# Placement of the scratch tile for squared residual chunks after the FFN sublayers

A Trainium2 kernel in raw Bass, reviewed for correctness before it was run.

## The reference

~~~python
import math
import jax, jax.numpy as jnp
from jax import lax
import numpy as np
D_MODEL = 1024
BATCH = 1
SEQ = 512
DEPTH = 2
N_MIXERS = 2
N_RET_LAYERS = (DEPTH + 1) // 2
N_DSA_LAYERS = DEPTH // 2
D_FF = 2816
RMS_EPS = 1e-6
RET_HEADS = 4
RET_DK = D_MODEL // RET_HEADS
RET_DV = 2 * RET_DK
RET_CHUNK = 128
ROT_BASE = 10000.0
RET_IN = 2 * RET_HEADS * RET_DK + 2 * RET_HEADS * RET_DV
DSA_HEADS = 8
DSA_HEAD_DIM = D_MODEL // DSA_HEADS
DSA_Q_RANK = 256
DSA_KV_RANK = 256
IDX_HEADS = 8
IDX_DIM = 64
TOPK_MAX = 256
Q_BLOCK = 128
DSA_IN = DSA_Q_RANK + DSA_KV_RANK + IDX_DIM + IDX_HEADS
kernel_name = 'hybrid_retention_dsa_macaron'
def rmsnorm(x, g):
    xf = x.astype(jnp.float32)
    y = xf * lax.rsqrt(jnp.mean(xf * xf, axis=-1, keepdims=True) + RMS_EPS)
    return (y * g.astype(jnp.float32)).astype(x.dtype)
def layernorm(x, g, b):
    xf = x.astype(jnp.float32)
    mu = jnp.mean(xf, axis=-1, keepdims=True)
    var = jnp.mean(jnp.square(xf - mu), axis=-1, keepdims=True)
    y = (xf - mu) * lax.rsqrt(var + RMS_EPS)
    return (y * g.astype(jnp.float32) + b.astype(jnp.float32)).astype(x.dtype)
def swiglu(h, w_in, w_out):
    gate, up = jnp.split(h @ w_in, 2, axis=-1)
    return (jax.nn.silu(gate) * up) @ w_out
def rotate_pairs(t, cos, sin):
    tp = t.astype(jnp.float32).reshape(t.shape[:-1] + (t.shape[-1] // 2, 2))
    t0, t1 = tp[..., 0], tp[..., 1]
    c = cos[None, :, None, :]
    s = sin[None, :, None, :]
    out = jnp.stack([t0 * c - t1 * s, t1 * c + t0 * s], axis=-1)
    return out.reshape(t.shape).astype(t.dtype)
def retention(h, w_in, w_out):
    B, S, _ = h.shape
    H, dk, dv, C = RET_HEADS, RET_DK, RET_DV, RET_CHUNK
    n_chunks = S // C
    q, k, v, g = jnp.split(h @ w_in, [H * dk, 2 * H * dk, 2 * H * dk + H * dv], axis=-1)
    q = q.reshape(B, S, H, dk)
    k = k.reshape(B, S, H, dk)
    v = v.reshape(B, S, H, dv)
    pos = jnp.arange(S, dtype=jnp.float32)
    freq = 1.0 / (ROT_BASE ** jnp.linspace(0.0, 1.0, dk // 2, dtype=jnp.float32))
    ang = pos[:, None] * freq[None, :]
    cos, sin = jnp.cos(ang), jnp.sin(ang)
    q = rotate_pairs(q, cos, sin)
    k = rotate_pairs(k, cos, sin) * (dk ** -0.5)
    log_gamma = jnp.log(1.0 - 2.0 ** (-5.0 - jnp.arange(H, dtype=jnp.float32)))
    idx = jnp.arange(C, dtype=jnp.float32)
    diff = idx[:, None] - idx[None, :]
    inner_decay = jnp.where(diff[None] >= 0, jnp.exp(jnp.maximum(diff, 0.0)[None] * log_gamma[:, None, None]), 0.0)
    q_decay = jnp.exp((idx[None, :] + 1.0) * log_gamma[:, None])
    k_decay = jnp.exp((C - 1.0 - idx[None, :]) * log_gamma[:, None])
    chunk_decay = jnp.exp(C * log_gamma)
    def to_chunks(t):
        return t.reshape(B, n_chunks, C, H, t.shape[-1]).transpose(1, 0, 3, 2, 4)
    def step(state, inp):
        qc, kc, vc = inp
        scores = jnp.einsum('bhid,bhjd->bhij', qc, kc) * inner_decay[None]
        inner = jnp.einsum('bhij,bhje->bhie', scores, vc)
        cross = jnp.einsum('bhid,bhde->bhie', qc, state) * q_decay[None, :, :, None]
        new_state = state * chunk_decay[None, :, None, None] + jnp.einsum(
            'bhjd,bhje->bhde', kc * k_decay[None, :, :, None], vc)
        return new_state, inner + cross
    state0 = jnp.zeros((B, H, dk, dv), jnp.float32)
    _, out = lax.scan(step, state0, (to_chunks(q), to_chunks(k), to_chunks(v)))
    out = out.transpose(1, 0, 3, 2, 4).reshape(B, S, H, dv).astype(jnp.float32)
    out = out * lax.rsqrt(jnp.mean(out * out, axis=-1, keepdims=True) + RMS_EPS)
    out = out.reshape(B, S, H * dv).astype(h.dtype)
    return (jax.nn.silu(g) * out) @ w_out
def dsa_attention(h, w_in, q_norm, kv_norm, w_uq, w_qidx, kidx_g, kidx_b, w_uk, w_uv, w_out):
    B, S, _ = h.shape
    H, dh, HI, DI = DSA_HEADS, DSA_HEAD_DIM, IDX_HEADS, IDX_DIM
    n_blocks = S // Q_BLOCK
    top_k = min(TOPK_MAX, S // 4)
    c_q, c_kv, k_idx, w_idx = jnp.split(
        h @ w_in, [DSA_Q_RANK, DSA_Q_RANK + DSA_KV_RANK, DSA_Q_RANK + DSA_KV_RANK + IDX_DIM], axis=-1)
    c_q = rmsnorm(c_q, q_norm)
    c_kv = rmsnorm(c_kv, kv_norm)
    k_idx = layernorm(k_idx, kidx_g, kidx_b)
    w_idx = w_idx * (HI ** -0.5)
    key_pos = jnp.arange(S)
    batch_ix = jnp.arange(B)[:, None, None]
    def block(args):
        blk, cq_b, w_b = args
        q_pos = blk * Q_BLOCK + jnp.arange(Q_BLOCK)
        q_idx = (cq_b @ w_qidx).reshape(B, Q_BLOCK, HI, DI)
        dots = jnp.einsum('bthd,bsd->btsh', q_idx, k_idx) * (DI ** -0.5)
        score = jnp.einsum('btsh,bth->bts', jax.nn.relu(dots), w_b).astype(jnp.float32)
        causal = key_pos[None, :] <= q_pos[:, None]
        score = jnp.where(causal[None], score, -jnp.inf)
        _, sel = lax.top_k(score, top_k)
        valid = sel <= q_pos[None, :, None]
        c_sel = c_kv[batch_ix, sel]
        q = (cq_b @ w_uq).reshape(B, Q_BLOCK, H, dh)
        q_lat = jnp.einsum('bthd,rhd->bthr', q, w_uk)
        logits = jnp.einsum('bthr,btkr->bthk', q_lat, c_sel).astype(jnp.float32) * (dh ** -0.5)
        logits = jnp.where(valid[:, :, None, :], logits, -jnp.inf)
        p = jax.nn.softmax(logits, axis=-1).astype(c_sel.dtype)
        o_lat = jnp.einsum('bthk,btkr->bthr', p, c_sel)
        o = jnp.einsum('bthr,rhd->bthd', o_lat, w_uv)
        return o.reshape(B, Q_BLOCK, H * dh)
    cq_blocks = c_q.reshape(B, n_blocks, Q_BLOCK, DSA_Q_RANK).transpose(1, 0, 2, 3)
    w_blocks = w_idx.reshape(B, n_blocks, Q_BLOCK, HI).transpose(1, 0, 2, 3)
    out = lax.map(block, (jnp.arange(n_blocks), cq_blocks, w_blocks))
    out = out.transpose(1, 0, 2, 3).reshape(B, S, H * dh)
    return out @ w_out
def setup_inputs(seed: int = 0) -> dict:
    key = jax.random.key(seed)
    ks = iter(jax.random.split(key, 32))
    def w(shape, fan_in):
        return jax.random.normal(next(ks), shape, jnp.float32) * (fan_in ** -0.5)
    def gain(shape):
        return 1.0 + 0.02 * jax.random.normal(next(ks), shape, jnp.float32)
    NR, ND = N_RET_LAYERS, N_DSA_LAYERS
    return {
        'x': jax.random.normal(next(ks), (BATCH, SEQ, D_MODEL), jnp.float32),
        'norm_ffn1': gain((DEPTH, D_MODEL)),
        'w_ffn1_in': w((DEPTH, D_MODEL, 2 * D_FF), D_MODEL),
        'w_ffn1_out': w((DEPTH, D_FF, D_MODEL), D_FF),
        'norm_mix': gain((DEPTH, D_MODEL)),
        'norm_ffn2': gain((DEPTH, D_MODEL)),
        'w_ffn2_in': w((DEPTH, D_MODEL, 2 * D_FF), D_MODEL),
        'w_ffn2_out': w((DEPTH, D_FF, D_MODEL), D_FF),
        'ret_w_in': w((NR, D_MODEL, RET_IN), D_MODEL),
        'ret_w_out': w((NR, RET_HEADS * RET_DV, D_MODEL), RET_HEADS * RET_DV),
        'dsa_w_in': w((ND, D_MODEL, DSA_IN), D_MODEL),
        'dsa_q_norm': gain((ND, DSA_Q_RANK)),
        'dsa_kv_norm': gain((ND, DSA_KV_RANK)),
        'dsa_w_uq': w((ND, DSA_Q_RANK, DSA_HEADS * DSA_HEAD_DIM), DSA_Q_RANK),
        'dsa_w_qidx': w((ND, DSA_Q_RANK, IDX_HEADS * IDX_DIM), DSA_Q_RANK),
        'dsa_kidx_g': gain((ND, IDX_DIM)),
        'dsa_kidx_b': 0.02 * jax.random.normal(next(ks), (ND, IDX_DIM), jnp.float32),
        'dsa_w_uk': w((ND, DSA_KV_RANK, DSA_HEADS, DSA_HEAD_DIM), DSA_KV_RANK),
        'dsa_w_uv': w((ND, DSA_KV_RANK, DSA_HEADS, DSA_HEAD_DIM), DSA_KV_RANK),
        'dsa_w_out': w((ND, DSA_HEADS * DSA_HEAD_DIM, D_MODEL), DSA_HEADS * DSA_HEAD_DIM),
        'final_norm': gain((D_MODEL,)),
    }
def reference(x, norm_ffn1, w_ffn1_in, w_ffn1_out, norm_mix, norm_ffn2, w_ffn2_in, w_ffn2_out,
              ret_w_in, ret_w_out, dsa_w_in, dsa_q_norm, dsa_kv_norm, dsa_w_uq, dsa_w_qidx,
              dsa_kidx_g, dsa_kidx_b, dsa_w_uk, dsa_w_uv, dsa_w_out, final_norm):
    for layer in range(DEPTH):
        x = x + 0.5 * swiglu(rmsnorm(x, norm_ffn1[layer]), w_ffn1_in[layer], w_ffn1_out[layer])
        h = rmsnorm(x, norm_mix[layer])
        j = layer // N_MIXERS
        if layer % N_MIXERS == 0:
            x = x + retention(h, ret_w_in[j], ret_w_out[j])
        else:
            x = x + dsa_attention(h, dsa_w_in[j], dsa_q_norm[j], dsa_kv_norm[j], dsa_w_uq[j],
                                  dsa_w_qidx[j], dsa_kidx_g[j], dsa_kidx_b[j], dsa_w_uk[j],
                                  dsa_w_uv[j], dsa_w_out[j])
        x = x + 0.5 * swiglu(rmsnorm(x, norm_ffn2[layer]), w_ffn2_in[layer], w_ffn2_out[layer])
    return rmsnorm(x, final_norm)
_drawn_inputs = setup_inputs
def setup_inputs(seed=0):
    import zlib
    import numpy as np
    out = dict(_drawn_inputs(seed))
    spreads = {}
    factors = {'norm_ffn1': 3.043,
     'norm_ffn2': 4.071,
     'dsa_q_norm': 5.059,
     'dsa_kv_norm': 8.0,
     'dsa_kidx_g': 5.427,
     'dsa_kidx_b': 5.04,
     'final_norm': 2.95}
    for name, (base, spread) in spreads.items():
        noise = np.random.default_rng([zlib.crc32(name.encode()), seed]).standard_normal(out[name].shape)
        drawn = base * np.exp(spread * noise) if base else spread * noise
        out[name] = __import__('jax').numpy.asarray(drawn.astype(out[name].dtype))
    for name, factor in factors.items():
        out[name] = (out[name] * factor).astype(out[name].dtype)
    return out
~~~

## The kernel before

This version failed with a data race:

~~~text
RaceCondition: Single-core race (core 0)
WRITE(rot_sin_156) without proper synchronization with prior op READ(ffn_square_196) which is Pool instruction #55, but this WRITE is only synchronized with Pool instructions through #40. The current op is SDMA packets on HWDGE queue of SP (qSPDynamicHW) engines 0,1,2,3,4,5,6,7,8,9,10,11,12,13,14,15 (#52 on engine 0).
Prior Instruction I-746 :  PL TensorTensor wait:S[squares_done]>=R[Pool_tmp_743] out=[dt.float32@square_sum_93_set:[[512, 128], [1, 512]]] in=[dt.float32@square_sum_93_set:[[512, 128], [1, 512]], dt.float32@ffn_square_196_set:[[512, 128], [1, 512]]] op=AluOpType.add  update:S[squares_done]++1
Current Instruction I-287 :  SP DMACopy out=[dt.float32@rot_sin_156_set:[[512, 128], [1, 512]]] in=[dt.float32@rotary_in_set+65536:[[512, 128], [1, 512]]] queue=qSPDynamicHW mode=Copy oob_is_err=True cce_op=AluOpType.bypass single_packet=False ant_dge_precooked=True  update:S[rotary_loaded]+=16
~~~

Parts that the change does not touch are left out, as marked.

~~~python
from contextlib import ExitStack
import numpy as np
import concourse.bass as bass
from concourse import mybir
P = 128
D_MODEL, SEQ, D_FF = 1024, 512, 2816
EPS = 1e-6
CHUNKS = D_MODEL // P
BLOCKS = SEQ // P
FF_TILES = D_FF // P
RET_HEADS, RET_DK, RET_DV = 4, 256, 512
ROT_BASE = 10000.0
RET_TILES = RET_HEADS * RET_DV // P
V_TILES = RET_DV // P
HEADS, HEAD_DIM = 8, 128
RANK = 256
IDX_HEADS, IDX_DIM = 8, 64
IDX_COLS = IDX_DIM + IDX_HEADS
TOP_K = min(256, SEQ // 4)
MASKED, TAKEN = -3.0e38, -3.4e38
UNSELECTED = -1.0e37
UNIT = 2048
HALF_TILES = FF_TILES // 2
OUT_UNIT = HALF_TILES * P
FFN_OUT_UNITS = 2 * CHUNKS
RET_HEAD_UNITS = 6
RET_IN_UNITS, RET_OUT_UNITS = RET_HEADS * RET_HEAD_UNITS, CHUNKS
DSA_OUT_UNITS = 4
DSA_SIZES = [UNIT, CHUNKS * IDX_COLS, UNIT // 2, UNIT // 2, RANK // P * IDX_HEADS * IDX_DIM] \
    + [UNIT] * (3 + DSA_OUT_UNITS)
DSA_UNITS = len(DSA_SIZES)
assert DSA_UNITS % 2 == 0
SUBLAYERS = ("ffn", "ret", "ffn", "ffn", "dsa", "ffn")
UNITS_OF = {"ffn": FFN_OUT_UNITS, "ret": RET_IN_UNITS + RET_OUT_UNITS, "dsa": DSA_UNITS}
FIRST_UNIT = [sum(UNITS_OF[k] for k in SUBLAYERS[:s]) for s in range(len(SUBLAYERS) + 1)]
TILES_OF = {"ffn": FF_TILES, "ret": RET_TILES, "dsa": 0}
FIRST_TILE = [sum(TILES_OF[k] for k in SUBLAYERS[:s]) for s in range(len(SUBLAYERS) + 1)]
STATS = []
for _s, _kind in enumerate(SUBLAYERS):
    STATS.append(("norm", _s))
    if _kind == "ret":
        STATS += [("head", h) for h in range(RET_HEADS)]
STATS.append(("norm", len(SUBLAYERS)))
POOL_CHUNKS = CHUNKS // 2
HALF_CHUNKS, HALF_SEQ = CHUNKS // 2, SEQ // 2
GROUP_TILES = 4
GROUPS = FF_TILES // GROUP_TILES
REST = list(range(GROUPS * GROUP_TILES, FF_TILES))
PRODUCTS = ("x11w11", "S1T1", "S2T2", "x12w21", "S3T3", "S4w22", "x22T4")
N_PRODUCTS = len(PRODUCTS)
QUADS = ("w11", "w12", "w22", "w21")
REST_PARTS = CHUNKS // 2
PARTS = REST_PARTS + 2 * N_PRODUCTS * GROUPS
PART = 2 * 4 * P
TURNED = 2 + 4 * GROUPS
OUT_SLOTS = 4
OUT_BANKS = (4, 5, 0, 1, 4, 5, 4, 5)
GATED_ORDER = [8, 9, 10, 0, 1, 2, 3, 4, 5, 6, 7, 11, 12, 13, 14, 15, 20, 21, 16, 17, 18, 19]
FP32, FP32R = mybir.dt.float32, mybir.dt.float32r
ALU = mybir.AluOpType
ACT = mybir.ActivationFunctionType
def stat_count(which):
    return STATS.index(which) + 1
def broadcast_count(which):
    return len([w for w in STATS[:stat_count(which)]
                if w[0] == "head" or w[1] == len(SUBLAYERS) or SUBLAYERS[w[1]] == "ret"])
def square_ops(which):
    if which == ("norm", 0):
        return 2 + 2 * POOL_CHUNKS
    if which == ("norm", len(SUBLAYERS)):
        return 1 + 2 * (CHUNKS - 1)
    return {"norm": 1 + 2 * CHUNKS, "head": V_TILES - 1}[which[0]]
def squares_before(which):
    return sum(square_ops(w) for w in STATS[:STATS.index(which)])
def hybrid_trunk_kernel(nc, x_in, w_ffn_in, w_ffn_out, w_ret_in, w_ret_out, w_dsa, w_dsa_idx,
                        gains_in, rotary_in, decay_in, out):
    with ExitStack() as ctx:
        build(nc, ctx, x_in, w_ffn_in, w_ffn_out, w_ret_in, w_ret_out, w_dsa, w_dsa_idx,
              gains_in, rotary_in, decay_in, out)
def build(nc, ctx, x_in, w_ffn_in, w_ffn_out, w_ret_in, w_ret_out, w_dsa, w_dsa_idx,
          gains_in, rotary_in, decay_in, out):
    LINE = 128
    base = (nc.sbuf_base + 63) // 64 * 64
    def at(name, offset, width, dtype=FP32):
        return nc.alloc_sbuf_tensor_at(name, [P, width], dtype, offset=offset)
    def row(name, offset, widths, dtype=FP32):
        tensors = []
        for n, width in enumerate(widths):
            tensors.append(at(f"{name}{n}", offset, width, dtype))
            offset += 4 * width
        return tensors
    GAINS = 7 * CHUNKS + 6
    gains = at("gains", base, GAINS)
    minus_gains = at("minus_gains", base + 256, GAINS)
    minus_half = at("minus_half", base + 512, 16)
    mean_sq = at("mean_sq", base + 576, BLOCKS)
    r_col = at("r_col", base + 608, BLOCKS)
    head_r_col = at("head_r_col", base + 640, BLOCKS)
    small_end = base + 672
    x_at = (small_end + LINE - 1) // LINE * LINE
    chunk = 4 * SEQ
    x_res = at("x_res", x_at, CHUNKS * SEQ)
    xn_hi = at("xn_hi", x_at + CHUNKS * chunk, CHUNKS * SEQ, FP32R)
    xn_lo = at("xn_lo", x_at + 2 * CHUNKS * chunk, CHUNKS * SEQ, FP32R)
    sums_at = x_at + 3 * CHUNKS * chunk
    SUM = HALF_CHUNKS * HALF_SEQ
    s_raw = [at(f"s_raw{n}", sums_at + 8 * SUM * n + 4 * SUM, SUM) for n in range(4)]
    s_lo = [at(f"s_lo{n}", sums_at + 8 * SUM * n + 4 * SUM, SUM, FP32R) for n in range(4)]
    s_hi = [at(f"s_hi{n}", sums_at + 8 * SUM * n, SUM, FP32R) for n in range(4)]
    gated_at = sums_at + 4 * 8 * SUM
    gated_raw = at("gated_raw", gated_at, FF_TILES * SEQ)
    gated_lo = at("gated_lo", gated_at, FF_TILES * SEQ, FP32R)
    room = gated_at + FF_TILES * chunk
    quad = [at(f"quad_{name}", room + 8192 * n, UNIT) for n, name in enumerate(QUADS)]
    part_at = [room + 4 * 8192 + 8192 * n for n in (2, 3, 1, 0)]
    part_hi = [at(f"part_hi{n}", part_at[n], PART, FP32R) for n in range(4)]
    part_lo = [at(f"part_lo{n}", part_at[n] + 4 * PART, PART, FP32R) for n in range(4)]
    post = room + 8 * 8192
    p1, u2, v, p5 = [[at(f"{name}_{t}", post + 4096 * n + chunk * t, SEQ) for t in range(2)]
                      for n, name in enumerate(("p1", "u2", "v", "p5"))]
    rest_gated = at("rest_gated", post + 4096, BLOCKS * 2 * P)
    square_sum = at("square_sum", post + 16384, SEQ)
    identity = at("identity", post + 16384 + chunk, P)
    ones = at("ones", post + 16384 + chunk + 4 * P, P)
    rest_at = {0: post, 2: post, 3: gated_at, 5: room}
    rest_raw = {s: at(f"rest_raw{s}", a, 2 * UNIT) for s, a in rest_at.items()}
    hi_at = [part_at[2] + chunk * n for n in range(4)] + [part_at[3] + chunk * n for n in range(4)] \
        + [room + chunk * n for n in range(FF_TILES - 8)]
    gated_hi = [at(f"gated_hi{n}", a, SEQ, FP32R) for n, a in enumerate(hi_at)]
    out_slot_at = [sums_at, sums_at + 8 * OUT_UNIT, part_at[0], part_at[0] + 8 * OUT_UNIT]
    out_raw = [at(f"out_raw{n}", a, OUT_UNIT) for n, a in enumerate(out_slot_at)]
    out_lo = [at(f"out_lo{n}", a, OUT_UNIT, FP32R) for n, a in enumerate(out_slot_at)]
    out_hi = [at(f"out_hi{n}", a + 4 * OUT_UNIT, OUT_UNIT, FP32R) for n, a in enumerate(out_slot_at)]
    w_raw = row("w_raw", sums_at, [UNIT] * 2)
    w_hi = row("w_hi", sums_at + 2 * 4 * UNIT, [UNIT] * 2, FP32R)
    w_lo = row("w_lo", gated_at, [UNIT] * 2, FP32R)
    first_temp = at("first_temp", gated_at + 16 * chunk, 4 * SEQ)
    sum_part = at("sum_part", gated_at + 12 * chunk, HALF_CHUNKS * HALF_SEQ)
    last_temp = at("last_temp", sums_at, SEQ)
    last_diagonal = at("last_diagonal", sums_at + chunk, SEQ)
    top = gated_at + 2 * 4 * UNIT
    def place(name, width, dtype=FP32):
        nonlocal top
        t = at(name, top, width, dtype)
        top += (4 * width + 31) // 32 * 32
        return t
    ret_hi = place("ret_hi", RET_TILES * SEQ, FP32R)
    ret_lo = place("ret_lo", RET_TILES * SEQ, FP32R)
    assert top <= part_at[3] + 4 * PART
    q_rot = place("q_rot", 2 * SEQ)
    k_rot = place("k_rot", 2 * SEQ)
    v_tok = place("v_tok", BLOCKS * RET_DV)
    from_key = [sum(SEQ - P * i for i in range(j)) for j in range(BLOCKS + 1)]
    to_query = [sum(P * (i + 1) for i in range(b)) for b in range(BLOCKS + 1)]
    scores = place("scores", from_key[BLOCKS])
    r_head = place("r_head", SEQ)
    ret_square = place("ret_square", SEQ)
    ret_temp = place("ret_temp", 4 * SEQ)
    ret_r_norm = place("ret_r_norm", SEQ)
    ret_diagonal = place("ret_diagonal", SEQ)
    rot_cos = place("rot_cos", SEQ)
    rot_sin = place("rot_sin", SEQ)
    decay = place("decay", SEQ)
    assert top <= post + 16384
    top = arena = gated_at + 2 * 4 * UNIT
    q_heads = place("q_heads", HEADS * SEQ)
    o_hi = nc.alloc_sbuf_tensor_at("o_hi", [P, HEADS * SEQ], FP32R, offset=arena)
    k_heads = place("k_heads", HEADS * SEQ)
    v_at = top
    v_heads = place("v_heads", BLOCKS * D_MODEL)
    latents = nc.alloc_sbuf_tensor_at("latents", [P, 2 * BLOCKS * RANK], FP32, offset=v_at)
    o_lo = nc.alloc_sbuf_tensor_at("o_lo", [P, HEADS * SEQ], FP32R, offset=top)
    latent_hi = [place(f"latent_hi{n}", SEQ, FP32R) for n in range(4)]
    latent_lo = [place(f"latent_lo{n}", SEQ, FP32R) for n in range(4)]
    k_idx = place("k_idx", SEQ)
    q_idx = place("q_idx", IDX_HEADS * IDX_DIM // P * SEQ)
    idx_scores = place("idx_scores", to_query[BLOCKS])
    select_bias = place("select_bias", to_query[BLOCKS])
    probs_t = [place(f"probs_t{n}", SEQ) for n in range(3)]
    k_tok = place("k_tok", BLOCKS * IDX_DIM)
    k_twice = place("k_twice", BLOCKS * P)
    idx_w = place("idx_w", BLOCKS * IDX_HEADS)
    k_mean = place("k_mean", BLOCKS)
    sum_sq = place("sum_sq", 3 * BLOCKS)
    mean_sq3 = place("mean_sq3", 3 * BLOCKS)
    r_col3 = place("r_col3", 3 * BLOCKS)
    best8 = [place(f"best8_{n}", 8) for n in range(2)]
    minus_max = place("minus_max", 4)
    row_sum = place("row_sum", 4)
    row_inv = place("row_inv", 4)
    dsa_temp = place("dsa_temp", 4 * SEQ)
    dsa_r_norm = place("dsa_r_norm", SEQ)
    dsa_square = place("dsa_square", SEQ)
    dsa_diagonal = place("dsa_diagonal", SEQ)
    assert top <= post + 16384
    squares_at = {-1: at("first_square", gated_at + 8 * chunk, SEQ),
                  "ffn": at("ffn_square", post + 16384 - 2 * chunk, SEQ),
                  "ret": ret_square, "dsa": dsa_square}
    bank = [ctx.enter_context(nc.psum_tensor(f"bank{n}", [P, SEQ], FP32)) for n in range(8)]
    def sem(name):
        return ctx.enter_context(nc.semaphore(name))
    x_loaded = [sem(f"x_loaded{n}") for n in range(CHUNKS // 2)]
    gains_loaded, rotary_loaded = sem("gains_loaded"), sem("rotary_loaded")
    x_squared, x_squares_added = sem("x_squared"), sem("x_squares_added")
    decay_loaded, decay_reloaded = sem("decay_loaded"), sem("decay_reloaded")
    raw_loaded = [sem(f"raw_loaded{n}") for n in range(2)]
    w_hi_made, w_lo_made = sem("w_hi_made"), sem("w_lo_made")
    unit_done = sem("unit_done")
    half_done = sem("half_done")
    x_updated = sem("x_updated")
    xn_hi_made, xn_lo_made = sem("xn_hi_made"), sem("xn_lo_made")
    squares_done = sem("squares_done")
    stat_done = sem("stat_done")
    mean_done = sem("mean_done")
    r_col_done = sem("r_col_done")
    diagonal_done = sem("diagonal_done")
    broadcast_done = sem("broadcast_done")
    r_ready = sem("r_ready")
    temp_filled = sem("temp_filled")
    silu_done = sem("silu_done")
    gated_done = sem("gated_done")
    gated_hi_made, gated_lo_made = sem("gated_hi_made"), sem("gated_lo_made")
    vector_step = sem("vector_step")
    qk_rotated = sem("qk_rotated")
    v_scaled = sem("v_scaled")
    scores_done, scores_decayed = sem("scores_done"), sem("scores_decayed")
    ret_out_done = sem("ret_out_done")
    ret_squared = sem("ret_squared")
    consts_made = sem("consts_made")
    latents_copied, latents_squared, latents_scaled = (
        sem("latents_copied"), sem("latents_squared"), sem("latents_scaled"))
    k_copied, k_centred, k_squared, k_scaled = (
        sem("k_copied"), sem("k_centred"), sem("k_squared"), sem("k_scaled"))
    mean3_done, r_col3_done = sem("mean3_done"), sem("r_col3_done")
    latents_turned, k_turned = sem("latents_turned"), sem("k_turned")
    latent_hi_made, latent_lo_made, k_idx_made = (
        sem("latent_hi_made"), sem("latent_lo_made"), sem("k_idx_made"))
    q_idx_done, q_idx_copied = sem("q_idx_done"), sem("q_idx_copied")
    dots_done, relu_done, weighted = sem("dots_done"), sem("relu_done"), sem("weighted")
    causal_done, bias_made = sem("causal_done"), sem("bias_made")
    proj_done, proj_copied = sem("proj_done"), sem("proj_copied")
    logits_done, max_done, exp_done, probs_done = (
        sem("logits_done"), sem("max_done"), sem("exp_done"), sem("probs_done"))
    idx_copied, idx_turned = sem("idx_copied"), sem("idx_turned")
    probs_turned, probs_t_copied = sem("probs_turned"), sem("probs_t_copied")
    o_done, o_hi_made, o_lo_made = sem("o_done"), sem("o_hi_made"), sem("o_lo_made")
    quad_loaded = [sem(f"quad_{name}_loaded") for name in QUADS]
    rest_loaded = [sem(f"rest_loaded{n}") for n in range(REST_PARTS)]
    out_loaded = [sem(f"out_loaded{n}") for n in range(OUT_SLOTS)]
    minus_gains_made = sem("minus_gains_made")
    sums_made = sem("sums_made")
    part_hi_made, part_lo_made, part_used = sem("part_hi_made"), sem("part_lo_made"), sem("part_used")
    x22_scaled = sem("x22_scaled")
    s_made, s_hi_made, s_lo_made = sem("s_made"), sem("s_hi_made"), sem("s_lo_made")
    rest_gate_made, rest_gated_made = sem("rest_gate_made"), sem("rest_gated_made")
    p1_copied, p5_copied, u2_made, u3_made = (
        sem("p1_copied"), sem("p5_copied"), sem("u2_made"), sem("u3_made"))
    v_made, up1_made, up2_made = sem("v_made"), sem("up1_made"), sem("up2_made")
    gate1_summed, gate1_made, gate2_summed, gate2_made = (
        sem("gate1_summed"), sem("gate1_made"), sem("gate2_summed"), sem("gate2_made"))
    gated1_made, gated2_made = sem("gated1_made"), sem("gated2_made")
    gated_turned, gated_stored = sem("gated_turned"), sem("gated_stored")
    last_squared, final_diagonal_done = sem("last_squared"), sem("final_diagonal_done")
    y_done = sem("y_done")
    stored = sem("stored")
    block = ctx.enter_context(nc.Block())
    STAT_BANK = 7
    DSA_BLOCKS = range(TOP_K // P, BLOCKS)
    DOTS = [(b, hh) for b in DSA_BLOCKS for hh in range(IDX_HEADS)]
    DOT_BANKS = (4, 5, 6, 7)
    PROJ_BANKS = (0, 1, 4, 5)
    STEPS = [(b, h) for b in range(BLOCKS) for h in range(HEADS)]
    ROUND_STEPS = range(8, 21)
    EARLY_ROUNDS = TOP_K // 8 - len(ROUND_STEPS)
    POOL_SPLITS = (DSA_UNITS - DSA_OUT_UNITS - 2, DSA_UNITS - DSA_OUT_UNITS + 2)
    FIRST_LOGITS, FIRST_COPIED = (3 * 8 - 2, 3 * 8 - 1), 3 * 8 - 4
    Q_IDX_TILES = IDX_HEADS * IDX_DIM // P
    def first_rounds(c):
        return IDX_HEADS < c < len(DOTS)
    def cols(t, i, width=SEQ):
        return t[:, bass.ts(i, width)]
    def tile(t, i):
        return t[:, i * P:(i + 1) * P]
    def stage_of(u):
        return max(s for s in range(len(SUBLAYERS)) if FIRST_UNIT[s] <= u)
    def unit_size(u):
        s = stage_of(u)
        if SUBLAYERS[s] == "ffn":
            return OUT_UNIT
        return DSA_SIZES[u - FIRST_UNIT[s]] if SUBLAYERS[s] == "dsa" else UNIT
    def unit_bufs(u):
        s = stage_of(u)
        if SUBLAYERS[s] == "ffn":
            n = (u - FIRST_UNIT[s]) % OUT_SLOTS
            return out_raw[n], out_hi[n], out_lo[n]
        return w_raw[u % 2], w_hi[u % 2], w_lo[u % 2]
    def out_unit(n):
        return (n % 2, n // 2) if n < 4 else (n // 2, n % 2)
    def ffn_of(s):
        return SUBLAYERS[:s].count("ffn")
    def unit_loads(u):
        s = stage_of(u)
        n = u - FIRST_UNIT[s]
        if SUBLAYERS[s] == "ffn":
            return out_loaded[n % OUT_SLOTS], 16 * (FFN_OUT_UNITS // OUT_SLOTS * ffn_of(s) + n // OUT_SLOTS + 1)
        before = sum(UNITS_OF[k] for k in SUBLAYERS[:s] if k != "ffn")
        return raw_loaded[n % 2], 16 * (before // 2 + n // 2 + 1)
    def w_space_free(engine, u):
        s = stage_of(u)
        n = u - FIRST_UNIT[s]
        if SUBLAYERS[s] != "ffn" and n < 2:
            engine.wait_ge(unit_done, FIRST_UNIT[s] - 1)
    def part_slot(h):
        return (2, 3, 0, 1)[h] if h < REST_PARTS else (h - REST_PARTS) % 4
    def part_of(g, i, half):
        return REST_PARTS + 2 * (N_PRODUCTS * g + i) + half
    def part_before(h):
        return max(m for m in range(h) if part_slot(m) == part_slot(h))
    def parts_through(f, g, i):
        return PARTS * f + part_of(g, i, 1) + 1
    def quad_half(n, half):
        return quad[n][:, :].rearrange("p (t c) -> p t c", t=4)[:, :, 2 * P * half:2 * P * (half + 1)]
    def rest_part(s, h):
        return rest_raw[s][:, :].rearrange("p (t c) -> p t c", t=4)[:, :, 2 * P * h:2 * P * (h + 1)]
    def in_four(t):
        return t[:, :].rearrange("p (t c) -> p t c", t=4)
    def stat_bank(which):
        name, n = which
        return 0 if name == "norm" and n < len(SUBLAYERS) and SUBLAYERS[n] == "ffn" else STAT_BANK
    def rest_of(t):
        return cols(rest_gated, t, 2 * P).rearrange("p (n c) -> p n c", n=2)
    def gain(norm, k):
        return gains[:, bass.ds(norm * CHUNKS + k, 1)]
    def squares_of(e):
        return cols((q_rot, k_rot)[e // 2], e % 2)
    def latent_bank(n):
        return bank[(5, 6, 2, 3)[n]]
    def scores_of(b):
        return idx_scores[:, to_query[b]:to_query[b + 1]]
    def step_bufs(i):
        keys = P * (STEPS[i][0] + 1)
        return (keys, bank[(2, 0, 1)[i % 3]][:, :keys], cols(dsa_temp, i % 4)[:, :keys],
                bank[3 + i % 2][:, :keys], probs_t[i % 3][:, :keys], slice(i % 4, i % 4 + 1))
    def four_heads(t, q):
        part = t[:, :].rearrange("p (h t) -> p h t", h=HEADS)
        return part[:, 4 * (q % 2):4 * (q % 2) + 4, P * (q // 2):P * (q // 2 + 1)]
    def results_bank(q):
        return bank[5 + q % 3]
    @block.sync
    def _(sp):
        def load(u, source, pair=0):
            if u >= 2:
                sp.wait_ge(w_lo_made, u - 1 + 2 * pair)
            sp.dma_start(w_raw[u % 2][:, :source.shape[-1]], source).then_inc(raw_loaded[u % 2], 16)
        def load_first(u, source):
            sp.wait_ge(unit_done, FIRST_UNIT[stage_of(u)] - 2)
            sp.dma_start(w_raw[u % 2][:, :source.shape[-1]], source).then_inc(raw_loaded[u % 2], 16)
        def load_rest(s, h):
            f = ffn_of(s)
            source = w_ffn_in[f * FF_TILES + REST[0]:f * FF_TILES + REST[1] + 1].rearrange(
                "u p (a c) -> p u a c", a=2)[:, :, :, 2 * P * h:2 * P * (h + 1)]
            to = rest_raw[s][:, :].rearrange("p (u a c) -> p u a c", u=2, a=2)
            to = to[:, :, :, 2 * P * h:2 * P * (h + 1)]
            for n in range(2):
                sp.dma_start(to[:, n], source[:, n]).then_inc(rest_loaded[h], 16)
        def load_quad(s, g, n):
            f = ffn_of(s)
            at = {"w11": 0, "w21": 1, "w12": 2, "w22": 3}[QUADS[n]] * HALF_CHUNKS * P
            first = f * FF_TILES + GROUP_TILES * g
            source = w_ffn_in[first:first + GROUP_TILES].rearrange("u p c -> p u c")
            sp.dma_start(in_four(quad[n]), source[:, :, at:at + HALF_CHUNKS * P]).then_inc(quad_loaded[n], 16)
        for s, kind in enumerate(SUBLAYERS):
            u0 = FIRST_UNIT[s]
            if kind == "ffn":
                f = ffn_of(s)
                parts = PARTS * f
                if s == 0:
                    sp.dma_start(gains[:, :], gains_in).then_inc(gains_loaded, 16)
                elif SUBLAYERS[s - 1] == "ffn":
                    sp.wait_ge(unit_done, u0 - 1)
                elif SUBLAYERS[s - 1] == "ret":
                    sp.wait_ge(gated_lo_made, FIRST_TILE[s])
                else:
                    sp.wait_ge(o_lo_made, len(STEPS) // 4)
                for h in range(REST_PARTS):
                    load_rest(s, h)
                    if s == 0:
                        sp.dma_start(x_res[:, 2 * h * SEQ:(2 * h + 2) * SEQ],
                                     x_in[:, 2 * h * SEQ:(2 * h + 2) * SEQ]).then_inc(x_loaded[h], 16)
                if s > 0:
                    sp.wait_ge(unit_done, u0)
                if rest_at[s] == room:
                    sp.wait_ge(part_lo_made, parts + REST_PARTS)
                for g in range(GROUPS):
                    if g > 0:
                        sp.wait_ge(sums_made, 8 * (GROUPS * f + g))
                    load_quad(s, g, 0)
# ... lines 398 to 444 left out
    def _(pool):
# ... lines 446 to 452 left out
        def sum_norm_squares(s, chunk_ready, square):
            before = squares_before(("norm", s))
            nc.gpsimd.memset(square_sum[:, :], 0.0).then_inc(squares_done, 1)
            def chunk(k):
                chunk_ready(k)
                pool.wait_ge(squares_done, 2 * k + (before + 1))
# ... lines 459 to 463 left out
            if s == 0:
                for k in range(POOL_CHUNKS):
                    chunk(k)
                pool.wait_ge(x_squares_added, 2)
                pool.wait_ge(squares_done, before + 1 + 2 * POOL_CHUNKS)
                nc.gpsimd.tensor_tensor(square_sum[:, :], square_sum[:, :], cols(first_temp, 0), ALU.add)\
                    .then_inc(squares_done, 1)
            else:
                with pool.Fori(0, CHUNKS - int(s == len(SUBLAYERS))) as k:
                    chunk(k)
        def inverse_rms(which, to):
            pool.wait_ge(mean_done, stat_count(which))
# ... lines 476 to 478 left out
        for s, kind in enumerate(SUBLAYERS):
            u0 = FIRST_UNIT[s]
            inverse_rms(("norm", s), r_col)
            if kind == "ret":
                for h in range(RET_HEADS):
# ... lines 484 to 495 left out
                    inverse_rms(("head", h), head_r_col)
            if kind == "ffn":
                f = ffn_of(s)
                for g in range(GROUPS):
# ... lines 500 to 511 left out
            if kind == "dsa":
# ... lines 513 to 536 left out
                for u in range(u0 + POOL_SPLITS[0] + 1, u0 + POOL_SPLITS[1]):
                    split_unit(u)
            if kind == "ffn":
                pool.wait_ge(gated_turned, TURNED * (ffn_of(s) + 1))
            sum_norm_squares(s + 1, lambda k: pool.wait_ge(x_updated, k + (CHUNKS * s + 1)), squares_at[kind])
        inverse_rms(("norm", len(SUBLAYERS)), r_col)
    @block.scalar
    def _(act):
        copy = ACT.Copy
        def split_unit(u, pair=0):
# ... lines 547 to 550 left out
            act.wait_ge(loaded, count + 16 * pair)
            if n >= 2 and SUBLAYERS[stage_of(u)] != "ffn":
                act.wait_ge(unit_done, u - 1 + 2 * pair)
            nc.scalar.activation(hi[:, :size], raw[:, :size], copy).then_inc(w_hi_made, 1)
# ... lines 555 to 588 left out
        for s, kind in enumerate(SUBLAYERS):
            u0, tile0 = FIRST_UNIT[s], FIRST_TILE[s]
            last = s == len(SUBLAYERS) - 1
            if kind == "ffn":
                f = ffn_of(s)
                after_ffn = s > 0 and SUBLAYERS[s - 1] == "ffn"
                turned0, sums0 = TURNED * f, 8 * GROUPS * f
                if s > 0:
# ... lines 597 to 716 left out
                for d in range(CHUNKS):
                    for n in (2 * d + 2, 2 * d + 3):
                        if d > 1 and n < FFN_OUT_UNITS:
                            split_unit(u0 + n)
                        elif n >= FFN_OUT_UNITS and not last:
                            if SUBLAYERS[s + 1] == "ffn":
                                rest(s + 1, n - FFN_OUT_UNITS)
                            elif n == FFN_OUT_UNITS:
                                split_unit(u0 + n)
                    if not last:
                        residual(s, d)
                if not last and SUBLAYERS[s + 1] != "ffn":
                    split_unit(u0 + FFN_OUT_UNITS + 1)
            elif kind == "ret":
# ... lines 731 to 883 left out
    def _(dve):
# ... lines 885 to 941 left out
        for s, kind in enumerate(SUBLAYERS):
            u0, tile0 = FIRST_UNIT[s], FIRST_TILE[s]
            last = s == len(SUBLAYERS) - 1
            if kind == "ret":
                mean_square(("norm", s), D_MODEL)
                spread(("norm", s), r_col)
            if kind == "ffn":
                f = ffn_of(s)
                after_ffn = s > 0 and SUBLAYERS[s - 1] == "ffn"
                def minus_gain(k):
                    return minus_gains[:, bass.ds(s * CHUNKS + k, 1)]
# ... lines 953 to 1129 left out
                for d in range(CHUNKS):
# ... lines 1131 to 1133 left out
                    elif d == CHUNKS - 1 and not last:
                        if SUBLAYERS[s + 1] == "ffn":
                            rest(s + 1, 0)
                            rest(s + 1, 1)
# ... lines 1138 to 1143 left out
                    if 1 < d < CHUNKS - 1:
                        split_unit(u0 + n + 1)
                    elif d == CHUNKS - 1 and not last and SUBLAYERS[s + 1] != "ffn":
                        split_unit(u0 + n + 1)
            elif kind == "ret":
# ... lines 1149 to 1396 left out
    def _(pe):
# ... lines 1398 to 1430 left out
        for s, kind in enumerate(SUBLAYERS):
            u0, tile0 = FIRST_UNIT[s], FIRST_TILE[s]
            norm = ("norm", s)
            if kind == "ffn":
                f = ffn_of(s)
                parts0 = PARTS * f
# ... lines 1437 to 1779 left out
def laid_out(a):
# ... lines 1781 to 1818 left out
    norms += [by_partition(np.tile(f32[n][0], 2)) for n in ("dsa_kidx_g", "dsa_kidx_b")]
# ... lines 1820 to 1832 left out
def kernel(**inputs):
# ... lines 1834 to 1837 left out
    args = {k: nc.dram_tensor(k, v.shape, mybir.dt.from_np(v.dtype), kind="ExternalInput").ap()
            for k, v in arrays.items()}
    out = nc.dram_tensor("out", (P, CHUNKS, SEQ), FP32, kind="ExternalOutput").ap()
# ... lines 1841 to 1844 left out
~~~

## The change

After each FFN sublayer, Pool squares every updated chunk of the residual (before the final norm, all but the last) into a one-chunk scratch and adds it to `square_sum` for the next norm. The scratch shares memory with buffers of the FFN post-processing area and of the following sublayer. The change moves it from `post + 16384 - 2 * chunk` to `post + 3 * chunk`. There it lies clear of the rotary and decay tables, which the SP queue loads while Pool is still summing, and clear of the output-weight slots still in use.

~~~diff
--- before.py
+++ after.py
@@ -193,9 +193,9 @@
     dsa_square = place("dsa_square", SEQ)
     dsa_diagonal = place("dsa_diagonal", SEQ)
     assert top <= post + 16384
     squares_at = {-1: at("first_square", gated_at + 8 * chunk, SEQ),
-                  "ffn": at("ffn_square", post + 16384 - 2 * chunk, SEQ),
+                  "ffn": at("ffn_square", post + 3 * chunk, SEQ),
                   "ret": ret_square, "dsa": dsa_square}
     bank = [ctx.enter_context(nc.psum_tensor(f"bank{n}", [P, SEQ], FP32)) for n in range(8)]
     def sem(name):
         return ctx.enter_context(nc.semaphore(name))
~~~

## The check

The check is the build for the chip, then a run in the instruction-level simulator with its race detector on. The run must end, and the outputs must be finite and agree with the reference within bounds. The ways it can end:

A. it passes
B. a data race: two accesses to the same memory (SBUF, PSUM or DRAM) that nothing orders, a PSUM bank conflict among them
C. a semaphore race: a wait that different increments can meet, or an increment or clear that is not ordered with a wait and can change what the wait sees
D. deadlock or hang: instructions wait on each other for ever, whether the build finds the cycle, the simulator stops, or the run times out
E. NaN or inf turns up in an output or on the way
F. wrong values: finite, but they differ from the reference by more than the check allows
G. a read of memory that was never written or still holds another tile's data, or an access out of bounds
H. the build refuses the kernel: no space, an operand or instruction that the hardware rules do not allow, or a check of the builder such as low-precision accumulation
I. the chip stops the program with an error

## The review, before the run

Addresses below are in chunks of 2048 bytes from `gated_at`. `room` is 22, `post` is 54 and the arena ends at 62.

**The reported race.** The retention tiles start at 8 and run as follows:
- `ret_hi` and `ret_lo` end at 40, `v_tok` at 48, `scores` at 50.5.
- `ret_square` is 51.5–52.5 and `ret_temp` 52.5–56.5.
- `ret_r_norm` is 56.5–57.5 and `ret_diagonal` 57.5–58.5.
- `rot_cos` is 58.5–59.5, `rot_sin` 59.5–60.5 and `decay` 60.5–61.5.

The old `ffn_square` was 60–61, under both `rot_sin` and `decay`. The new one is 57–58 and touches none of the three tables loaded by DMA. The reported pair is gone, and so is the `decay` pair that would have followed it.

**Output-weight slots, in flight during the squares.** Slot 3 starts at `part_at[0] + 8 * OUT_UNIT`, which is 46 + 5.5 = 51.5, and ends at 57. The new tile begins exactly there, so PE reads and refills of that slot do not meet it.

**Retention after stage 0.** The tile overlaps `ret_r_norm` and `ret_diagonal`. `spread(("norm", s), r_col)` needs `r_col`, which Pool makes after `pool.wait_ge(mean_done, ...)`. That mean needs the complete `square_sum`. Both overlapping writes therefore follow the last Pool read through a chain of semaphores.

**Same FFN stage.** The tile covers `u2_1` (57–58) and the second half of `rest_gated` (56–58). Before squaring, Pool executes `pool.wait_ge(gated_turned, TURNED * (ffn_of(s) + 1))`. TURNED is 2 + 4·5 = 22, covering the rest tiles and all five groups. `u2` feeds the up and gate sums, these feed the gated products, and PE transposes those. The last use of `u2_1` should precede that count.

**FFN to FFN (stages 2 to 3).** The next `rest_raw` is at `gated_at` (0–8), so it is clear. The next write at 57–58 should be the rest gate. Its SiLU needs the input already scaled by `r_col`, hence after the squares. Group 0's `u2` comes after the rest products.

**`rest_raw` at `post` (54–62).** Stage 0 consumes it long before the squares. Stage 2 loads it only after `sp.wait_ge(gated_lo_made, FIRST_TILE[s])`, when the stage 0 squares are long finished.

**DSA after stage 3: least trust.** Small tiles end at 54.75, so `dsa_temp` is 54.75–58.75. The new scratch lies under its slots 2 (56.75–57.75) and 3 (57.75–58.75). The old place met only `dsa_square` and `dsa_diagonal`.
- If anything filled `dsa_temp` with `x` times gain as chunks arrive, it would race with Pool.
- The visible use is `step_bufs`, for attention, which is far after `r_col`.
- `broadcast_count` leaves DSA out, so its input needs no broadcast factor. Hi and lo can be made directly from `x_res` and the gain, with no temporary.
- The writers themselves are in parts not shown, so this is an inference.

**Final norm.** `last_temp` and `last_diagonal` are at `sums_at`, clear of the tile.

**Semaphore counts.** These are unchanged: one memset plus 2·8 operations is 17 per ordinary norm, which matches `square_ops`. The final norm has 1 + 2·7. The visible wait before each chunk's operations, `2 * k + (before + 1)`, agrees. The Trainium skill's GPSIMD Engine Reference says consecutive Pool instructions are no barrier between cores. Here each core reads only its own partitions, and the waits stand as well.

**Space, shape, dtype, numerics.** The width stays at SEQ fp32, the address is aligned and inside the arena, and no arithmetic changes. Each square is written before it is added, so no stale data is read.

The remaining doubt is that the earlier run stopped at the first retention boundary. Later stages of this layout are not shown to have run.

Chances: A 64%, B 21%, C 2%, D 4%, E 1%, F 5%, G 1%, H 1%, I 1%.

Forecast: A.

## The result

The version passed the check. It also gave the right result on a Trainium2 chip.

## Why

The change moves one tile and touches no instruction order, so two things decide: which neighbours the tile now overlaps, and whether those overlaps are ordered. Below, one unit is `chunk` = 2048 bytes counted from `gated_at`. Then `room` is 22, `post` is 54 and `square_sum` starts at 62.

**The reported pair.** The retention tiles place `rot_cos` at 58.5–59.5, `rot_sin` at 59.5–60.5 and `decay` at 60.5–61.5. The old tile, `post + 16384 - 2 * chunk`, was 60–61. Pool read it while SP's load of `rot_sin` was ordered only behind earlier Pool instructions, which is the pair the earlier run printed. The new tile, `post + 3 * chunk`, is 57–58 and shares no byte with the three tables. The missing order between the load and the squares is therefore no longer needed.

**The gap is narrow.** Output slot 3 starts at `part_at[0] + 8 * OUT_UNIT`, which is 46 + 5.5 = 51.5, and its raw/low and high halves end at 57. The squares run while the output chunks are still being finished. Between that slot and `rot_cos` only 57–58.5 is free, for a tile one unit wide.
- `post + 2 * chunk` would put the tile at 56–57, inside slot 3.
- `post + 4 * chunk` would put it at 58–59, over `rot_cos`.

Neither placement was run.

**Overlap with the retention norm.** The tile crosses `ret_r_norm` (56.5–57.5) and `ret_diagonal` (57.5–58.5). Vector's `spread(("norm", s), r_col)` needs `r_col`. Pool makes `r_col` in `inverse_rms`, after `pool.wait_ge(mean_done, stat_count(which))`, and the mean needs the finished `square_sum`. The norm's own data flow orders these writes behind the squares.

**Overlap within the FFN.** The tile is exactly `u2_1` and half of `rest_gated`. Before the sum, Pool runs `pool.wait_ge(gated_turned, TURNED * (ffn_of(s) + 1))`. `TURNED` is 2 + 4·5 = 22, so the wait covers the two rest tiles and all five groups. By then the gated products that depend on `u2` have been turned. Each chunk's squares also wait for `x_updated`, and by the reference an updated chunk depends on every gated tile, so the data flow should order this overlap as well. A shorter `gated_turned` wait was not run.

**Overlap with DSA.** `dsa_temp` is 54.75–58.75, so its slots 2 and 3 meet the tile. Its visible use, in `step_bufs`, is the attention, which comes long after the norm.

**Counts and numbers.** An ordinary norm still makes 1 + 2·8 = 17 increments, as `square_ops` says. No arithmetic changes.

The earlier failure and this pass differ by this one offset, so the move is what removed the reported race. The old tile also lay over part of `decay`. Whether that pair would have been reported next is not settled, because the run stopped at `rot_sin`. The other users of `dsa_temp` and the exact last read of `u2_1` are not visible. For those places the clean run, not a quoted line, is the evidence.

## On a chip

A simulator pass leaves open the real timing of the engines and DMA queues and the chip's own arithmetic; here the version also gave the right result on a Trainium2 chip. That rests on the reported result. Nothing shown tells how often it was run there.

## The review in hindsight

The forecast was right. The deciding step was to put every neighbour on one scale and find that "The new one is 57–58 and touches none of the three tables loaded by DMA". The second step was that slot 3 "ends at 57" and "The new tile begins exactly there". With both sides closed, the overlaps that remained were the FFN's own buffers, `rest_raw` at `post`, the retention norm's tiles and `dsa_temp`. The review worked these through and found the order for the retention norm in `mean_done` and `r_col`.

It named `dsa_temp` as least trusted and marked its conclusion there as an inference. The clean run reported no race there; it does not show how the DSA input is made.

One statement went further than the evidence: "so is the `decay` pair that would have followed it". The overlap of the old tile with `decay` is a fact of the layout. That a race on it would have followed is not, since the order of the `decay` load is not visible.

## What to carry to other kernels

When a scratch tile is moved to escape a race, list every buffer that shares its new bytes in each phase, with numeric start and end, and name what orders each one. Check both directions: what puts the scratch's first write after the neighbour's last access, and what puts the neighbour's next write after the scratch's last access. Where the neighbour's writer waits, through semaphores, for the result that the scratch helps to make, that chain can give the second order but not the first. A DMA load of an input table has no such dependence by its data, so look for its own wait or for disjoint bytes. Check both edges of the gap, because here a shift of one chunk either way would have overlapped a weight slot or a table.
